# A change to a kernel

A Trainium2 kernel in Tile for eight cores. Each change is traced through the code before it is run; then its result is given, and at the end why.

## The inputs

From the reference program:

~~~python
D_MODEL = 2048
BATCH = 1
SEQ = 512
DEPTH = 1
RNN_WIDTH = D_MODEL // 2
RNN_BLOCKS = 16
RNN_BLOCK_DIM = RNN_WIDTH // RNN_BLOCKS
CONV_WIDTH = 4
LRU_C = 8.0
N_HEADS = 8
HEAD_DIM = 128
ATTN_WIDTH = N_HEADS * HEAD_DIM
IDX_HEADS = 16
IDX_DIM = 64
INDEX_TOPK_MAX = 256
Q_BLOCK = 64
D_FF = 4 * D_MODEL
NORM_EPS = 1e-6
SPLITS = (RNN_WIDTH, RNN_WIDTH, ATTN_WIDTH, ATTN_WIDTH, ATTN_WIDTH,
          IDX_HEADS * IDX_DIM, IDX_DIM, IDX_HEADS, D_MODEL, D_MODEL)
D_IN = sum(SPLITS)
SPLIT_OFFSETS = tuple(int(o) for o in np.cumsum(SPLITS)[:-1])
kernel_name = 'hybrid_rglru_dsa_gated_block'
_drawn_inputs = setup_float32
def setup_float32(seed: int = 0) -> dict:
    key = jax.random.key(0)
    ks = jax.random.split(key, 20)
    f32 = jnp.float32
    def nrm(k, shape, fan_in):
        return jax.random.normal(k, shape, f32) * (fan_in ** -0.5)
    x = jax.random.normal(ks[0], (BATCH, SEQ, D_MODEL), f32)
    norm_mix_g = 1.0 + 0.02 * jax.random.normal(ks[1], (DEPTH, D_MODEL), f32)
    w_in = nrm(ks[2], (DEPTH, D_MODEL, D_IN), D_MODEL)
    conv_w = nrm(ks[3], (DEPTH, CONV_WIDTH, RNN_WIDTH), CONV_WIDTH)
    conv_b = 0.02 * jax.random.normal(ks[4], (DEPTH, RNN_WIDTH), f32)
    w_rg_r = nrm(ks[5], (DEPTH, RNN_BLOCKS, RNN_BLOCK_DIM, RNN_BLOCK_DIM), RNN_BLOCK_DIM)
    b_rg_r = 0.02 * jax.random.normal(ks[6], (DEPTH, RNN_WIDTH), f32)
    w_rg_i = nrm(ks[7], (DEPTH, RNN_BLOCKS, RNN_BLOCK_DIM, RNN_BLOCK_DIM), RNN_BLOCK_DIM)
    b_rg_i = 0.02 * jax.random.normal(ks[8], (DEPTH, RNN_WIDTH), f32)
    u = jax.random.uniform(ks[9], (DEPTH, RNN_WIDTH), f32, 0.9, 0.999)
    a0 = u ** (1.0 / LRU_C)
    lru_lambda = jnp.log(a0) - jnp.log1p(-a0)
    w_branch_rnn = nrm(ks[10], (DEPTH, RNN_WIDTH, D_MODEL), RNN_WIDTH)
    w_branch_attn = nrm(ks[11], (DEPTH, ATTN_WIDTH, D_MODEL), ATTN_WIDTH)
    w_out = nrm(ks[12], (DEPTH, D_MODEL, D_MODEL), D_MODEL)
    norm_mlp_g = 1.0 + 0.02 * jax.random.normal(ks[13], (DEPTH, D_MODEL), f32)
    w_mlp_up = nrm(ks[14], (DEPTH, D_MODEL, D_FF), D_MODEL)
    w_mlp_down = nrm(ks[15], (DEPTH, D_FF, D_MODEL), D_FF)
    norm_final_g = 1.0 + 0.02 * jax.random.normal(ks[16], (D_MODEL,), f32)
    return {'x': x, 'norm_mix_g': norm_mix_g, 'w_in': w_in, 'conv_w': conv_w,
            'conv_b': conv_b, 'w_rg_r': w_rg_r, 'b_rg_r': b_rg_r, 'w_rg_i': w_rg_i,
            'b_rg_i': b_rg_i, 'lru_lambda': lru_lambda, 'w_branch_rnn': w_branch_rnn,
            'w_branch_attn': w_branch_attn, 'w_out': w_out, 'norm_mlp_g': norm_mlp_g,
            'w_mlp_up': w_mlp_up, 'w_mlp_down': w_mlp_down, 'norm_final_g': norm_final_g}
def setup_float32(seed=0):
    import zlib
    import numpy as np
    out = dict(_drawn_inputs(seed))
    spreads = {}
    factors = {'b_rg_r': 48.384, 'b_rg_i': 36.994, 'norm_mlp_g': 3.154, 'norm_final_g': 8.465}
    for name, (base, spread) in spreads.items():
        noise = np.random.default_rng([zlib.crc32(name.encode()), seed]).standard_normal(out[name].shape)
        drawn = base * np.exp(spread * noise) if base else spread * noise
        out[name] = __import__('jax').numpy.asarray(drawn.astype(out[name].dtype))
    for name, factor in factors.items():
        out[name] = (out[name] * factor).astype(out[name].dtype)
    return out
def setup_inputs():
    return {k: jnp.asarray(v).astype(jnp.bfloat16) for k, v in setup_float32(0).items()}
~~~

## The kernel

This version passes the check below. Parts that the changes do not touch are left out, as marked.

~~~python
import numpy as np
import ml_dtypes
import concourse.bass as bass
from concourse import mybir
BF = mybir.dt.bfloat16
F32 = mybir.dt.float32
ALU = mybir.AluOpType
ACTF = mybir.ActivationFunctionType
AX = mybir.AxisListType
ALL = ("core_a", "core_b", "hbm")
GROUPS = [list(range(8))]
S = 512
D = 2048
KD = 16
# ... lines 15 to 17 left out
O_RX, O_RG, O_Q, O_K, O_V, O_IQ, O_IK = 0, 1024, 2048, 3072, 4096, 5120, 6144
O_GA, O_GB = 6224, 6224 + 2048
V_G, V_CW, V_CB, V_BR, V_BI, V_LAM, V_GM = 0, 16, 20, 21, 22, 23, 24
NV = 26
def input_shard_spec():
    return {
        "conv_w": (None, None, ALL),
        "conv_b": (None, ALL),
        "w_rg_r": (None, ALL, None, None),
        "b_rg_r": (None, ALL),
        "w_rg_i": (None, ALL, None, None),
        "b_rg_i": (None, ALL),
        "lru_lambda": (None, ALL),
        "w_branch_rnn": (None, None, ALL),
        "w_branch_attn": (None, None, ALL),
        "w_out": (None, None, ALL),
        "norm_mlp_g": (None, ALL),
        "w_mlp_up": (None, None, ALL),
        "w_mlp_down": (None, ALL, None),
    }
def _tables():
    bf = ml_dtypes.bfloat16
# ... lines 40 to 46 stand in the diff
    dyn = np.zeros((8, 128, 768), np.float32)
    for r in range(8):
        for half in range(2):
            key = half * 256 + np.arange(256)
            for i in range(64):
                dyn[r, half * 64 + i, :256] = np.where(key <= r * 64 + i, 0.0, NEG)
        slope = 2.0 ** -(r + 1.0)
        k = np.arange(512)
        dyn[r, 0, 256:] = slope * (k // 128) * 128
        dyn[r, 1, 256:] = slope * (k % 128)
    return const, dyn.astype(bf)
def kernel(tc, ins, outs):
# ... lines 59 to 62 left out
    dyn_d = nc.inline_tensor(dyn_np, name="dyn_tab")
    w_in = ins["w_in"]
    sync_dep = mybir.DependencyInfo(mybir.DependencyClass.Sync, mybir.DependencyReason.DATA)
    def after(inst, prev):
        if prev is not None:
            tc.add_manual_dep(inst.ins, prev.ins.name, sync_dep, reason="load gating")
    pid_s = nc.sync.partition_id()
    from contextlib import ExitStack
    es = ExitStack()
    with es:
        P = es.enter_context(tc.tile_pool(name="sb", bufs=1))
        PS = es.enter_context(tc.tile_pool(name="ps", bufs=8, space=bass.MemoryType.PSUM))
        E = mybir.EngineType
        es.enter_context(tc.manual_schedule(engines={E.PE, E.Activation, E.DVE, E.Pool}))
        def ps_tile(shape, dt=F32):
            return PS.tile(shape, dt, name="bank", tag="bank")
        def T(name, shape, dt, tag=None, bufs=1):
            return P.tile(shape, dt, name=name, tag=tag or name, bufs=bufs)
        wsrc = w_in[0].rearrange("(k p) c -> p k c", p=128)
        xsrc = ins["x"][0].rearrange("(m p) c -> p m c", p=128)
        def load_win(name, off, gate=None):
            t = T(name, [128, KD, 128], BF, tag="w4", bufs=8)
            d = nc.sync.dma_start(out=t[:], in_=wsrc[:, :, bass.ds(pid_s * 128 + off, 128)])
            after(d, gate)
            return t
        def load_gate(name, off, gate=None):
            t = T(name, [128, KD, 256], BF, tag="w8", bufs=2)
            d = nc.sync.dma_start(out=t[:], in_=wsrc[:, :, bass.ds(pid_s * 256 + off, 256)])
            after(d, gate)
            return t
        cst = T("cst", [128, 576], BF)
        vec = T("vec", [32, 128], BF)
        xown = T("xown", [64, D], BF, tag="s4", bufs=2)
        w_ikw = T("w_ikw", [128, KD, 80], BF, tag="w8", bufs=2)
# ... lines 97 to 102 stand in the diff
        stackI = cst[:, 256:320]
        gsel_b = cst[:, 320:448]
        ones2 = cst[0:2, 448:576]
        nc.scalar.dma_start(out=vec[V_CW:V_CW + 4], in_=ins["conv_w"][0])
        nc.scalar.dma_start(out=vec[V_CB:V_CB + 1], in_=ins["conv_b"][:, :])
        nc.scalar.dma_start(out=vec[V_BR:V_BR + 1], in_=ins["b_rg_r"][:, :])
        nc.scalar.dma_start(out=vec[V_BI:V_BI + 1], in_=ins["b_rg_i"][:, :])
        nc.scalar.dma_start(out=vec[V_LAM:V_LAM + 1], in_=ins["lru_lambda"][:, :])
# ... lines 111 to 116 stand in the diff
        iqG = T("iqG", [128, 8, 128], BF)
# ... lines 118 to 127 stand in the diff
            s = cc.sems[nsem[0]]
            nsem[0] += 1
            inc = cc.remote_dma_broadcast_einops(dst, src, remote_sem=s, **kw)
            return s, inc
        def recv(si, dst):
            cc.wait_inc(si[0], si[1], acquire=[dst])
        pre = T("w_up", [128, KD * 1024], BF, tag="w_up")
        wq_h = pre[:, 0:2048].rearrange("p (k f) -> p k f", k=KD)
        wq_l = pre[:, 2048:4096].rearrange("p (k f) -> p k f", k=KD)
        wk_h = pre[:, 4096:5376].rearrange("p (k f) -> p k f", k=KD)
        wk_l = pre[:, 5376:6656].rearrange("p (k f) -> p k f", k=KD)
        xoT = pre[:, 6656:7680].rearrange("p (k f) -> p k f", k=KD)
        for b in range(2):
            pt = ps_tile([128, 8, 64], BF)
            for kk in range(8):
                k = b * 8 + kk
                nc.tensor.transpose(pt[:, kk, :], xown[:, k * 128:(k + 1) * 128], ident[0:64, 0:64])
            nc.vector.tensor_copy(xoT[:, b * 8:b * 8 + 8, :], pt[:])
# ... lines 146 to 165 stand in the diff
            for j in range(0, KD, 4):
                gb = gcol[:, j:j + 4].unsqueeze(2).to_broadcast([128, 4, n])
                tmp = T("tmp", [128, 4, n], F32, tag="f32w", bufs=6)
# ... lines 169 to 180 stand in the diff
        nc.tensor.transpose(pv2[:, 0:NV], vec[0:NV, :], ident[0:NV, 0:NV])
        rbo = T("rbo", [128, 64], F32)
        nc.scalar.copy(rbo[:], pb[:])
        vT = T("vT", [128, NV], F32)
        nc.scalar.copy(vT[:], pv2[:, 0:NV])
        cb = vT[:, V_CB:V_CB + 1]
        rbv = rbc.rearrange("p (r f) -> p r f", r=8)
        s_rb = send(rbv, rbo[:], repeat="R p f -> S p R f")
        recv(s_rb, rbv)
        xT = T("xT", [128, KD, S], BF, tag="big_xT")
        def scale_x(k):
            nc.vector.tensor_scalar(xT[:, k, :].rearrange("p (r f) -> p r f", r=8), xr(k), gcol[:, k:k + 1], None, ALU.mult)
        ps_iq = ps_tile([128, S])
        def iq_mm(ks):
            for w in (wq_h, wq_l):
                for k in ks:
                    i = nc.tensor.matmul(ps_iq[:], lhsT=w[:, k, :], rhs=xr(k), start=(w is wq_h and k == 0), stop=(w is wq_l and k == KD - 1))
            return i
# ... lines 199 to 228 stand in the diff
        nc.vector.tensor_copy(iqT[64:128, :, 1, :], iq_v[64:128])
        nc.vector.tensor_tensor(iqT[64:128, :, 0, :], iq_v[0:64], iqT[0:64, :, 0, :], ALU.subtract)
        nc.vector.tensor_tensor(iqT[0:64, :, 1, :], iq_v[64:128], iqT[64:128, :, 1, :], ALU.subtract)
        s_iq = send(iqG[:], iqT.rearrange("p s h f -> p (s h f)"), rearrange="R p (S f) -> S p R f", sizes={"S": 8})
        recv(s_iq, iqG[:])
        for k in range(12, 16):
            scale_x(k)
        iwd = T("iwd", [128, 8, 64], BF)
        for p in range(8):
            nc.gpsimd.tensor_scalar(iwd[:, p, :], stackI, iwc[:, 1, p:p + 1], None, ALU.mult)
        def proj(w, c0=0):
            ps = ps_tile([128, S])
            first = None
            for k in range(KD):
                i = nc.tensor.matmul(ps[:], lhsT=w[:, k, c0:c0 + 128], rhs=xT[:, k, :], start=(k == 0), stop=(k == KD - 1))
                first = first or i
            return ps, first
        hb = T("hbias", [128, 2], F32)
        nc.gpsimd.tensor_scalar(hb[:], vT[:, V_BR:V_BI + 1], 0.5, None, ALU.mult)
        sp = T("sp", [128, 8], F32)
        lam = vT[:, V_LAM:V_LAM + 1]
        nc.gpsimd.tensor_scalar(sp[:, 0:1], lam, 0.0, -1.0, ALU.min, ALU.mult)
        nc.scalar.activation(sp[:, 1:2], lam, ACTF.Abs)
        nc.scalar.activation(sp[:, 2:3], sp[:, 1:2], ACTF.Exp, scale=-1.0)
        nc.scalar.activation(sp[:, 3:4], sp[:, 2:3], ACTF.Ln, bias=1.0)
        nc.gpsimd.tensor_tensor(sp[:, 4:5], sp[:, 0:1], sp[:, 3:4], ALU.add)
        c2 = T("c2", [128, 2], F32)
        nc.gpsimd.tensor_scalar(c2[:, 0:1], sp[:, 4:5], -4.0, None, ALU.mult)
        nc.gpsimd.tensor_scalar(c2[:, 1:2], sp[:, 4:5], -2.0, None, ALU.mult)
# ... lines 258 to 270 stand in the diff
        rx = T("rx", [128, 3 + S], BF)
        nc.gpsimd.memset(rx[:, 0:3], 0.0)
        nc.gpsimd.tensor_tensor(rx[:, 3:3 + S], rxu[:], rbc[:], ALU.mult)
        pr = ps_tile([128, 4])
        for m in range(4):
            nc.tensor.matmul(pr[:, m:m + 1], lhsT=rbc[0:1, m * 128:(m + 1) * 128], rhs=ones_f[0:1, 0:1], start=True, stop=True)
        rstd = T("rstd", [128, 4], F32)
        nc.scalar.copy(rstd[:], pr[:])
        ps_s = ps_tile([128, 256])
        rls = []
        def heads(p):
            for h in range(2):
                nc.tensor.matmul(ps_s[h * 64:(h + 1) * 64, :], lhsT=iwd[:, p, :], rhs=rls[p][:, h * 256:(h + 1) * 256],
                                 start=(p == 0), stop=(p == 7), skip_group_check=True)
        for p in range(8):
# ... lines 286 to 293 stand in the diff
                nc.scalar.activation(rl[:], ps_l[:], ACTF.Relu, scale=iwc[:, 2, p:p + 1])
            else:
                nc.vector.tensor_scalar(rl[:], ps_l[:], iwc[:, 2, p:p + 1], 0.0, ALU.mult, ALU.max)
            rls.append(rl)
            if p >= 2:
                heads(p - 2)
        heads(6)
        heads(7)
        score = T("score", [128, 256], F32)
        nc.vector.tensor_tensor(score[:], ps_s[:], dynt[:, 0:256], ALU.add)
        vals = T("vals", [128, 129], F32)
# ... lines 305 to 311 left out
                nc.vector.match_replace(out=work[:], in_to_replace=v8, in_values=cur[:], imm_value=-BIG)
                cur = work
        vb = T("vb", [64, 129], F32)
        nc.vector.tensor_copy(vb[:], vals[64:128, ::-1])
        mn = T("mn", [64, 129], F32)
        nc.vector.tensor_tensor(mn[:], vals[0:64, :], vb[:], ALU.min)
        thrs = T("thrs", [128, 1], F32)
        nc.vector.tensor_reduce(out=thrs[0:64, :], in_=mn[:], axis=AX.X, op=ALU.max)
        nc.vector.tensor_scalar(thrs[0:64, :], thrs[0:64, :], -1e29, None, ALU.max)
        nc.vector.tensor_copy(thrs[64:128, :], thrs[0:64, :])
# ... lines 322 to 329 stand in the diff
        ps_c = ps_tile([128, S])
        for j in range(4):
            nc.tensor.matmul(ps_c[:], lhsT=cwd[:, j, :], rhs=rx[:, j:j + S], start=(j == 0), stop=(j == 3))
        xc = T("xc", [128, S], F32, tag="f32w", bufs=6)
        nc.scalar.activation(xc[:], ps_c[:], ACTF.Identity, bias=cb)
# ... lines 335 to 341 stand in the diff
        nc.gpsimd.tensor_tensor(qT[:], qu[:], rbc[:], ALU.mult)
        ps_r = ps_tile([128, S])
        nc.tensor.matmul(ps_r[:], lhsT=bd[:, 0, :], rhs=xcb[:], start=True, stop=True)
        ps_i = ps_tile([128, S])
        nc.tensor.matmul(ps_i[:], lhsT=bd[:, 1, :], rhs=xcb[:], start=True, stop=True)
        thr = T("thr", [128, S], F32, tag="f32w", bufs=6)
        nc.scalar.activation(thr[:], ps_r[:], ACTF.Tanh, bias=hb[:, 0:1], scale=0.5)
        thi = T("thi", [128, S], F32, tag="f32w", bufs=6)
        nc.scalar.activation(thi[:], ps_i[:], ACTF.Tanh, bias=hb[:, 1:2], scale=0.5)
        Tz = T("Tz", [128, S], F32, tag="f32w", bufs=6)
# ... lines 352 to 367 stand in the diff
            for k in range(KD):
# ... lines 369 to 384 stand in the diff
        mT = T("mT", [128, 4, 64], BF)
# ... lines 386 to 425 stand in the diff
            nk = (qc + 1) * 128
            a = ps_a[qc] = ps_tile([128, S])
            nc.tensor.matmul(a[:, :nk], lhsT=qT[:, qc * 128:(qc + 1) * 128], rhs=kT[:, :nk], start=True, stop=False)
            for kc in range(qc + 1):
                nc.tensor.matmul(a[:, kc * 128:(kc + 1) * 128], lhsT=maskG[:, kc, qc * 128:(qc + 1) * 128], rhs=negI,
                                 start=False, stop=False, skip_group_check=True)
            nc.tensor.matmul(a[:, :nk], lhsT=ones2, rhs=al[:, :nk], start=False, stop=True)
            nm = T("nm", [128, 1], F32, tag="nm", bufs=4)
            nc.vector.tensor_reduce(out=nm[:], in_=a[:, :nk], axis=AX.X, op=ALU.max, negate=True)
            pe = T("pe", [128, S], BF, tag="pe", bufs=2)
            sm = T("sm", [128, 1], F32, tag="sm", bufs=4)
            nc.scalar.activation(pe[:, :nk], a[:, :nk], ACTF.Exp, bias=nm[:], accum_out=sm[:])
            rs = T("rs", [128, 1], F32, tag="rs", bufs=4)
            nc.vector.reciprocal(rs[:], sm[:])
            nc.vector.tensor_scalar(pe[:, :nk], pe[:, :nk], rs[:], None, ALU.mult)
            pn[qc] = pe
        def att_b(qc):
            ps_t = ps_tile([128, 4, 128], BF)
            for kc in range(qc + 1):
                nc.tensor.transpose(ps_t[:, kc, :], pn[qc][:, kc * 128:(kc + 1) * 128], ident)
            t = pT[qc] = T("pT", [128, 4, 128], BF, tag="pT", bufs=2)
            nc.scalar.copy(t[:, :qc + 1, :], ps_t[:, :qc + 1, :])
        def att_c(qc):
            h = qc // 2
            if qc % 2 == 0:
                ps_y[h] = ps_tile([128, 256])
            for kc in range(qc + 1):
                nc.tensor.matmul(ps_y[h][:, (qc % 2) * 128:(qc % 2 + 1) * 128], lhsT=vt[:, kc, :], rhs=pT[qc][:, kc, :],
                                 start=(kc == 0), stop=(kc == qc))
        def att_send(h):
            ybT = T(f"ybT{h}", [128, 256], BF)
# ... lines 457 to 517 stand in the diff
            hb_, pst = [], []
            for mm in range(2):
                m = 2 * h + mm
                ps_h = ps_tile([128, 256])
                for k in range(KD):
                    g_o = nc.tensor.matmul(ps_h[:], lhsT=mG[h][:, k // 2, k % 2, mm * 128:(mm + 1) * 128], rhs=w_oh[k // 8][:, k % 8, :],
                                           start=(k == 0), stop=(k == KD - 1))
                hbf = T("hbf", [128, 256], BF, tag="hbf", bufs=2)
                nc.vector.scalar_tensor_tensor(hbf[:], ps_h[:], 0.5, xres[:, m, :], ALU.mult, ALU.add)
                nc.vector.scalar_tensor_tensor(hrow[:, m, :], ps_h[:], 0.5, xres[:, m, :], ALU.mult, ALU.add)
                hb_.append(hbf)
                jk = T("jk", [128, 256], BF, tag="jk")
                nc.scalar.activation(jk[:], hrow[:, m, :], ACTF.Square, accum_out=ssl[:, m:m + 1])
            for mm in range(2):
                ps_t = ps_tile([128, 2, 128], BF)
                for t in range(2):
                    nc.tensor.transpose(ps_t[:, t, :], hb_[mm][:, t * 128:(t + 1) * 128], ident)
                nc.vector.tensor_scalar(hT[:, 0, mm * 128:(mm + 1) * 128], ps_t[:, 0, :], vT[:, V_GM:V_GM + 1], None, ALU.mult)
# ... lines 536 to 553 stand in the diff
        cc = cm3.__enter__()
# ... lines 555 to 562 stand in the diff
        r2 = T("r2", [128, 4], F32)
        for h in range(2):
            nc.vector.tensor_reduce(out=ssm[:, 2 * h:2 * h + 2], in_=ssG[h].rearrange("p r m -> p m r"), axis=AX.X, op=ALU.add)
        nc.vector.tensor_scalar(ssm[:], ssm[:], 1.0 / D, EPS, ALU.mult, ALU.add)
        nc.vector.reciprocal(r2[:], ssm[:])
        actT = T("actT", [128, 8, S], BF, tag="w8", bufs=2)
        part2 = T("part2", [128, 2, D], BF, tag="w8", bufs=2)
        def up(h, f):
# ... lines 571 to 581 stand in the diff
                nc.tensor.matmul(pd[:], lhsT=actT[:, f, m * 128:(m + 1) * 128], rhs=w_dn[f][:, c * 512:(c + 1) * 512],
                                 start=(f == 0), stop=(f == 7))
            part = part2[:, m % 2]
            if c % 2 == 0:
                nc.vector.tensor_scalar(part[:, c * 512:(c + 1) * 512], pd[:], r2[:, m:m + 1], None, ALU.mult)
# ... lines 587 to 600 stand in the diff
            ps_n = ps_tile([128, 1])
            nc.tensor.matmul(ps_n[:], lhsT=gself[:], rhs=sf[:], start=True, stop=True)
            sd = T("sd", [128, 1], F32, tag="sd", bufs=2)
            nc.scalar.activation(sd[:], ps_n[:], ACTF.Sqrt, bias=eps_t[:], scale=1.0 / D)
            rf = T("rf", [128, 1], F32, tag="rf", bufs=2)
            nc.vector.reciprocal(rf[:], sd[:])
            ob = T("ob", [128, 256], BF, tag="ob", bufs=2)
# ... lines 608 to 632 stand in the diff
~~~

## The check

Each version is built for the chip and then run in the instruction-level simulator with its race detector on. The run must end, and the outputs must be finite and agree with the reference within bounds. A version can fail by a data race, a semaphore race, a deadlock, NaN or inf, wrong values, a read of memory that it has not written, or a refusal by the build. The simulator fills memory that was never written with NaN and refuses most reads of bytes that still belong to an earlier tile. Tile gives a tile its slot at its first write; tiles of one tag take their slots in the order in which the code first writes them, while other ready work may be reordered; a deadlock over slots is found when the kernel is built. The race detector takes semaphore waits and drains, with what follows from them, as order. Queue order serves between TensorE's matmuls and transposes, except in the row-tile case below; on another engine it does not order a compute instruction's write after an earlier compute instruction's read, whatever the distance. It also counts as data races, when nothing orders them, two engines on one PSUM bank and 32-partition quadrant, reads included; two matmuls from different row tiles of one tiling mode into one bank and quadrant; and two Pool instructions in which different Q7 cores both read or both write the same 16 partitions, the cores being counted from each operand's start partition. A wait on an engine's compute instruction covers its earlier compute instructions. Most reads of SBUF or PSUM bytes last written under another tensor's name are refused, padding included.

## Change 1, to the kernel above

~~~diff
--- before.py
+++ after.py
@@ -40,7 +40,7 @@
     p = np.arange(128)
     ident = (p[:, None] == p[None, :]).astype(np.float32)
     stack = (p[:, None] % 64 == np.arange(64)[None, :]).astype(np.float32)
-    gsel = (p[:, None] % 16 == p[None, :] % 16).astype(np.float32)
+    gsel = (p[:, None] // 8 == p[None, :] // 8).astype(np.float32)
     ones2 = np.zeros((128, 128), np.float32)
     ones2[:2] = 1.0
     const = np.concatenate([ident, NEG * ident, stack, gsel, ones2], axis=1).astype(bf)
@@ -97,6 +97,7 @@
         nc.scalar.dma_start(out=cst[:], in_=const_d[:, :])
         nc.scalar.dma_start(out=vec[V_G:V_G + 16], in_=ins["norm_mix_g"][0].rearrange("(k p) -> k p", p=128))
         nc.sync.dma_start(out=xown[:], in_=ins["x"][0, bass.ds(pid_s * 64, 64), :])
+        nc.sync.dma_start(out=w_ikw[:], in_=wsrc[:, :, O_IK:O_IK + 80])
         w_iq = load_win("w_iq", O_IQ)
         ident = cst[:, 0:128]
         negI = cst[:, 128:256]
@@ -111,6 +112,8 @@
         nc.scalar.dma_start(out=vec[V_GM:V_GM + 2], in_=ins["norm_mlp_g"][0].rearrange("(k p) -> k p", p=128))
         eps_t = T("eps_t", [128, 1], F32)
         nc.gpsimd.memset(eps_t[:], EPS)
+        bd = T("bd", [128, 2, 128], BF)
+        nc.gpsimd.memset(bd[:], 0.0)
         ones_f = T("ones_f", [64, 128], F32)
         nc.gpsimd.memset(ones_f[:], 1.0)
         xraw = T("xraw", [128, 2, 8, 8, 64], BF, tag="big_x")
@@ -118,10 +121,7 @@
         ikG = T("ikG", [128, 2, S], BF)
         rbc = T("rbc", [128, S], F32)
         maskG = T("maskG", [128, 4, S], BF)
-        yG = T("yG", [128, 2, 8 * S], BF, tag="y16")
-        yaG = yG[:, 0].rearrange("p (r f) -> p r f", r=8)
-        ybG = [yG[:, 1, h * 2048:(h + 1) * 2048].rearrange("p (r f) -> p r f", r=8) for h in range(2)]
-        cm1 = tc.collective(replica_groups=GROUPS, sems=9, shared_outs=[t[:] for t in [xraw, iqG, ikG, rbc, maskG, yG]])
+        cm1 = tc.collective(replica_groups=GROUPS, sems=6, shared_outs=[t[:] for t in [xraw, iqG, ikG, rbc, maskG]])
         cc = cm1.__enter__()
         nsem = [0]
         def send(dst, src, **kw):
@@ -146,20 +146,28 @@
             s = send(xraw[:, b].rearrange("p r k f -> p r (k f)"), xoT[:, b * 8:b * 8 + 8, :].rearrange("p k f -> p (k f)"),
                      repeat="R p f -> S p R f")
             recv(s, xraw[:, b].rearrange("p r k f -> p r (k f)"))
-            if b == 0:
-                nc.sync.dma_start(out=w_ikw[:], in_=wsrc[:, :, O_IK:O_IK + 80])
-        w_rx = load_win("w_rx", O_RX)
+        ident_f = T("ident_f", [64, 64], F32)
+        g_x = nc.gpsimd.tensor_copy(ident_f[:], ident[0:64, 0:64])
+        w_rx = load_win("w_rx", O_RX, g_x)
+        w_rg = load_win("w_rg", O_RG)
+        dynt = T("dynt", [128, 768], BF)
+        nc.sync.dma_start(out=dynt[:], in_=dyn_d[bass.ds(pid_s, 1), :, :].rearrange("o p f -> p (o f)"))
+        for i, wn in enumerate(["w_rg_r", "w_rg_i"]):
+            for b in range(2):
+                nc.sync.dma_start(out=bd[b * 64:(b + 1) * 64, i, b * 64:(b + 1) * 64], in_=ins[wn][0, b])
         def xr(k):
             return xraw[:, k // 8, :, k % 8, :]
         pv = ps_tile([128, 32], BF)
         nc.tensor.transpose(pv[:, 0:16], vec[0:16, :], ident[0:16, 0:16])
         gcol = T("gcol", [128, 16], F32)
         nc.vector.tensor_copy(gcol[:], pv[:, 0:16])
-        ident_f = T("ident_f", [64, 64], F32)
-        nc.gpsimd.tensor_copy(ident_f[:], ident[0:64, 0:64])
-        jo = T("junk", [128, D], BF, tag="w8", bufs=2)
         sso = T("sso", [64, 4], F32)
-        nc.scalar.activation(jo[0:64, :], xown[:], ACTF.Square, accum_out=sso[:, 0:1])
+        ps_g = ps_tile([64, 64])
+        for k in range(KD):
+            nc.tensor.matmul(ps_g[:], lhsT=xoT[:, k, :], rhs=xoT[:, k, :], start=(k == 0), stop=(k == KD - 1))
+        gdg = T("gdg", [64, 64], F32)
+        nc.vector.tensor_tensor(gdg[:], ps_g[:], ident[0:64, 0:64], ALU.mult)
+        nc.vector.tensor_reduce(out=sso[:, 0:1], in_=gdg[:], axis=AX.X, op=ALU.add)
         nc.scalar.activation(sso[:, 1:2], sso[:, 0:1], ACTF.Sqrt, bias=eps_t[0:64, :], scale=1.0 / D)
         nc.vector.reciprocal(sso[:, 2:3], sso[:, 1:2])
         def split(w, hi, lo, n, engs):
@@ -169,12 +177,35 @@
                 engs[j // 4].tensor_tensor(tmp[:], w[:, j:j + 4, :], gb, ALU.mult)
                 nc.scalar.copy(hi[:, j:j + 4, :], tmp[:])
                 yield lambda j=j, tmp=tmp: nc.vector.tensor_tensor(lo[:, j:j + 4, :], tmp[:], hi[:, j:j + 4, :], ALU.subtract)
-        for lo_op in list(split(w_iq, wq_h, wq_l, 128, [nc.vector, nc.gpsimd, nc.vector, nc.gpsimd])):
+        ik_lo = list(split(w_ikw, wk_h, wk_l, 80, [nc.vector] * 4))
+        for lo_op in ik_lo:
+            lo_op()
+        iq_lo = list(split(w_iq, wq_h, wq_l, 128, [nc.vector, nc.gpsimd, nc.vector, nc.gpsimd]))
+        for lo_op in iq_lo:
             lo_op()
         dg = T("dg", [64, 64], F32)
         nc.gpsimd.tensor_scalar(dg[:], ident[0:64, 0:64], sso[:, 2:3], None, ALU.mult)
-        for lo_op in list(split(w_ikw, wk_h, wk_l, 80, [nc.vector] * 4)):
-            lo_op()
+        ps_o = ps_tile([64, 80])
+        for i in range(2 * KD):
+            w = wk_h if i < KD else wk_l
+            nc.tensor.matmul(ps_o[:], lhsT=xoT[:, i % KD, :], rhs=w[:, i % KD, :], start=(i == 0), stop=(i == 2 * KD - 1))
+        ikr = T("ikr", [64, 128], F32)
+        nc.vector.tensor_scalar(ikr[:, 0:64], ps_o[:, 0:64], sso[:, 2:3], None, ALU.mult)
+        nc.vector.tensor_scalar(ikr[:, 64:128], ps_o[:, 0:64], sso[:, 2:3], None, ALU.mult)
+        ps_ik = ps_tile([128, 64])
+        nc.tensor.transpose(ps_ik[:], ikr[:], ident_f[:])
+        ikT = T("ikT", [128, 2, 64], BF)
+        nc.scalar.copy(ikT[:, 0, :], ps_ik[:])
+        nc.vector.tensor_tensor(ikT[:, 1, :], ps_ik[:], ikT[:, 0, :], ALU.subtract)
+        iwc = T("iwc", [128, 3, 8], F32)
+        iw_v = ps_o[:, 64:80].rearrange("p (a b) -> p a b", b=2)
+        nc.vector.tensor_copy(iwc[0:64, 0, :], iw_v[:, :, 0])
+        nc.vector.tensor_copy(iwc[64:128, 0, :], iw_v[:, :, 1])
+        s_ik = send(ikG[:], ikT[:], repeat="R p t f -> S p t (R f)")
+        recv(s_ik, ikG[:])
+        nc.gpsimd.tensor_scalar(iwc[:, 1, :], iwc[:, 0, :], 0.0, 2.0, ALU.is_ge, ALU.mult)
+        nc.gpsimd.tensor_scalar(iwc[:, 1, :], iwc[:, 1, :], -1.0, None, ALU.add)
+        nc.gpsimd.tensor_tensor(iwc[:, 2, :], iwc[:, 0, :], iwc[:, 1, :], ALU.mult)
         pb = ps_tile([128, 64])
         nc.tensor.matmul(pb[:], lhsT=ones_f[:], rhs=dg[:], start=True, stop=True)
         pv2 = ps_tile([128, 32], BF)
@@ -199,30 +230,9 @@
         iq_mm(range(0, 8))
         for k in range(8):
             scale_x(k)
-        ps_o = ps_tile([64, 80])
-        for i in range(2 * KD):
-            w = wk_h if i < KD else wk_l
-            nc.tensor.matmul(ps_o[:], lhsT=xoT[:, i % KD, :], rhs=w[:, i % KD, :], start=(i == 0), stop=(i == 2 * KD - 1))
-        ikr = T("ikr", [64, 128], F32)
-        nc.vector.tensor_scalar(ikr[:, 0:64], ps_o[:, 0:64], sso[:, 2:3], None, ALU.mult)
-        nc.vector.tensor_scalar(ikr[:, 64:128], ps_o[:, 0:64], sso[:, 2:3], None, ALU.mult)
         g_iq = iq_mm(range(8, 16))
-        ps_ik = ps_tile([128, 64])
-        nc.tensor.transpose(ps_ik[:], ikr[:], ident_f[:])
-        iwc = T("iwc", [128, 3, 8], F32)
-        iw_v = ps_o[:, 64:80].rearrange("p (a b) -> p a b", b=2)
-        nc.vector.tensor_copy(iwc[0:64, 0, :], iw_v[:, :, 0])
-        nc.vector.tensor_copy(iwc[64:128, 0, :], iw_v[:, :, 1])
         for k in range(8, 12):
             scale_x(k)
-        ikT = T("ikT", [128, 2, 64], BF)
-        nc.scalar.copy(ikT[:, 0, :], ps_ik[:])
-        nc.vector.tensor_tensor(ikT[:, 1, :], ps_ik[:], ikT[:, 0, :], ALU.subtract)
-        s_ik = send(ikG[:], ikT[:], repeat="R p t f -> S p t (R f)")
-        recv(s_ik, ikG[:])
-        nc.gpsimd.tensor_scalar(iwc[:, 1, :], iwc[:, 0, :], 0.0, 2.0, ALU.is_ge, ALU.mult)
-        nc.gpsimd.tensor_scalar(iwc[:, 1, :], iwc[:, 1, :], -1.0, None, ALU.add)
-        nc.gpsimd.tensor_tensor(iwc[:, 2, :], iwc[:, 0, :], iwc[:, 1, :], ALU.mult)
         iqT = T("iqT", [128, 8, 2, 64], BF, tag="s2")
         iq_v = ps_iq.rearrange("p (s f) -> p s f", s=8)
         nc.scalar.copy(iqT[0:64, :, 0, :], iq_v[0:64])
@@ -258,13 +268,6 @@
         cwd = T("cwd", [128, 4, 128], BF)
         for j in range(4):
             nc.gpsimd.tensor_scalar(cwd[:, j, :], ident, vT[:, V_CW + j:V_CW + j + 1], None, ALU.mult)
-        bd = T("bd", [128, 2, 128], BF)
-        nc.gpsimd.memset(bd[:], 0.0)
-        dynt = T("dynt", [128, 768], BF)
-        nc.sync.dma_start(out=dynt[:], in_=dyn_d[bass.ds(pid_s, 1), :, :].rearrange("o p f -> p (o f)"))
-        for i, wn in enumerate(["w_rg_r", "w_rg_i"]):
-            for b in range(2):
-                nc.sync.dma_start(out=bd[b * 64:(b + 1) * 64, i, b * 64:(b + 1) * 64], in_=ins[wn][0, b])
         ps_rx, g_rx = proj(w_rx)
         rxu = T("rxu", [128, S], F32, tag="f32w", bufs=6)
         nc.scalar.copy(rxu[:], ps_rx[:])
@@ -286,8 +289,8 @@
             ps_l = ps_tile([128, S])
             i = nc.tensor.matmul(ps_l[:], lhsT=iqG[:, p, :], rhs=ikG[:, 0, :], start=True, stop=False)
             if p == 0:
-                w_rg = load_win("w_rg", O_RG, i)
                 w_q = load_win("w_q", O_Q, i)
+                w_k = load_win("w_k", O_K, i)
             nc.tensor.matmul(ps_l[:], lhsT=iqG[:, p, :], rhs=ikG[:, 1, :], start=False, stop=True)
             rl = T("rl", [128, S], BF, tag="rl", bufs=3)
             if p % 2 == 0:
@@ -322,8 +325,8 @@
         um = T("um", [128, 256], BF)
         nc.vector.tensor_scalar(um[:], score[:], thrs[:], None, ALU.is_lt)
         ps_rg, g_rg = proj(w_rg)
-        w_k = load_win("w_k", O_K, g_rg)
         w_v = load_win("w_v", O_V, g_rg)
+        w_ga = load_gate("w_ga", O_GA, g_rg)
         rgu = T("rgu", [128, S], F32, tag="f32w", bufs=6)
         nc.scalar.copy(rgu[:], ps_rg[:])
         nc.gpsimd.tensor_tensor(rgu[:], rgu[:], rbc[:], ALU.mult)
@@ -335,7 +338,32 @@
         xcb = T("xcb", [128, S], BF)
         nc.gpsimd.tensor_copy(xcb[:], xc[:])
         ps_q, g_q = proj(w_q)
-        w_ga = load_gate("w_ga", O_GA, g_q)
+        w_up = T("w_up", [128, 2, KD, 512], BF)
+        upsrc = ins["w_mlp_up"][0].rearrange("(k p) c -> p k c", p=128)
+        wosrc = ins["w_out"][0].rearrange("(k p) c -> p k c", p=128)
+        dnsrc = ins["w_mlp_down"][0].rearrange("(f p) c -> p f c", p=128)
+        w_dn, w_oh, n_up = [], [], [0]
+        def load_up(n, g):
+            for i in range(n_up[0], n_up[0] + n):
+                h, k = i // 4, i % 4 * 4
+                after(nc.sync.dma_start(out=w_up[:, h, k:k + 4, :], in_=upsrc[:, k:k + 4, h * 512:h * 512 + 512]), g)
+            n_up[0] += n
+        def load_dn(g):
+            f = len(w_dn)
+            t = T("w_dn", [128, D], BF, tag="w4", bufs=8)
+            after(nc.sync.dma_start(out=t[:], in_=dnsrc[:, f, :]), g)
+            w_dn.append(t)
+        def load_wo(g):
+            kh = len(w_oh)
+            t = T("w_o", [128, 8, 256], BF, tag="w4", bufs=8)
+            after(nc.sync.dma_start(out=t[:], in_=wosrc[:, kh * 8:kh * 8 + 8, :]), g)
+            w_oh.append(t)
+        def load_br(name, src, g):
+            t = T(name, [128, 8, 256], BF, tag="w4", bufs=8)
+            after(nc.sync.dma_start(out=t[:], in_=ins[src][0].rearrange("(k p) c -> p k c", p=128)), g)
+            return t
+        w_gb = load_gate("w_gb", O_GB, g_q)
+        w_brr = load_br("w_brr", "w_branch_rnn", g_q)
         qu = T("qu", [128, S], F32, tag="f32w", bufs=6)
         nc.scalar.activation(qu[:], ps_q[:], ACTF.Copy, scale=128.0 ** -0.5)
         qT = T("qT", [128, S], BF)
@@ -352,16 +380,25 @@
         nc.scalar.activation(Tz[:], thr[:], ACTF.Tanh, bias=c2[:, 1:2], scale=c2[:, 1:2])
         at = thr
         nc.scalar.activation(at[:], thr[:], ACTF.Exp, bias=c2[:, 0:1], scale=c2[:, 0:1])
-        nc.gpsimd.tensor_scalar(Tz[:], Tz[:], 0.0, -0.25, ALU.min, ALU.mult)
         u1 = thi
-        nc.gpsimd.tensor_scalar(u1[:], thi[:], 1.0, None, ALU.add)
+        nc.scalar.activation(u1[:], thi[:], ACTF.Identity, bias=1.0)
         nc.gpsimd.tensor_tensor(u1[:], u1[:], xc[:], ALU.mult)
+        ap1 = T("ap1", [128, S], F32, tag="f32w", bufs=6)
+        nc.scalar.activation(ap1[:], at[:], ACTF.Identity, bias=1.0)
+        nc.gpsimd.tensor_tensor(u1[:], u1[:], ap1[:], ALU.mult)
+        sq, gl = Tz, rgu
+        nc.scalar.activation(sq[:], Tz[:], ACTF.Relu, scale=-0.25)
+        nc.scalar.activation(gl[:], rgu[:], ACTF.Gelu_apprx_tanh)
         ps_k, g_k = proj(w_k)
-        w_gb = load_gate("w_gb", O_GB, g_k)
+        w_bra = load_br("w_bra", "w_branch_attn", g_k)
+        load_wo(g_k)
+        load_wo(g_k)
         ku = T("ku", [128, S], F32, tag="f32w", bufs=6)
         nc.scalar.copy(ku[:], ps_k[:])
         kT = T("kT", [128, S], BF)
         nc.gpsimd.tensor_tensor(kT[:], ku[:], rbc[:], ALU.mult)
+        nc.scalar.activation(sq[:], sq[:], ACTF.Sqrt)
+        nc.gpsimd.tensor_tensor(u1[:], u1[:], sq[:], ALU.mult)
         ps_v = ps_tile([128, 4, 128])
         g_v = None
         for m in range(4):
@@ -369,16 +406,12 @@
                 i = nc.tensor.matmul(ps_v[:, m, :], lhsT=xT[:, k, m * 128:(m + 1) * 128], rhs=w_v[:, k, :],
                                      start=(k == 0), stop=(k == KD - 1))
                 g_v = g_v or i
+        xres = T("xres", [128, 4, 256], BF, tag="s2")
+        after(nc.sync.dma_start(out=xres[:], in_=xsrc[:, :, bass.ds(pid_s * 256, 256)]), g_v)
+        load_up(1, g_v)
         vt = T("vt", [128, 4, 128], BF)
         for m in range(4):
             nc.scalar.activation(vt[:, m, :], ps_v[:, m, :], ACTF.Copy, scale=rstd[:, m:m + 1])
-        sq, gl = Tz, rgu
-        nc.scalar.activation(gl[:], rgu[:], ACTF.Gelu_apprx_tanh)
-        nc.scalar.activation(sq[:], Tz[:], ACTF.Sqrt)
-        ap1 = T("ap1", [128, S], F32, tag="f32w", bufs=6)
-        nc.gpsimd.tensor_scalar(ap1[:], at[:], 1.0, None, ALU.add)
-        nc.gpsimd.tensor_tensor(u1[:], u1[:], ap1[:], ALU.mult)
-        nc.gpsimd.tensor_tensor(u1[:], u1[:], sq[:], ALU.mult)
         ps_m = ps_tile([128, 2, 128], BF)
         for j in range(2):
             nc.tensor.transpose(ps_m[:, j, :], um[:, j * 128:(j + 1) * 128], ident)
@@ -386,40 +419,37 @@
         nc.vector.tensor_copy(mT.rearrange("p (h j) q -> p j h q", h=2), ps_m.rearrange("p j (h q) -> p j h q", h=2))
         s_m = send(maskG[:], mT[:], repeat="R p k q -> S p k (R q)")
         recv(s_m, maskG[:])
+        cm1.__exit__(None, None, None)
+        yG = T("yG", [128, 2, 8 * S], BF, tag="y16")
+        yaG = yG[:, 0].rearrange("p (r f) -> p r f", r=8)
+        ybG = [yG[:, 1, h * 2048:(h + 1) * 2048].rearrange("p (r f) -> p r f", r=8) for h in range(2)]
+        mGt = T("mGt", [128, 2, 8, 2, 256], BF, tag="big_x")
+        mG = [mGt[:, h] for h in range(2)]
+        cm1 = tc.collective(replica_groups=GROUPS, sems=5, shared_outs=[yG[:], mGt[:]])
+        cc = cm1.__enter__()
+        nsem[0] = 0
         hs = T("hs", [128, S], F32, tag="f32w", bufs=6)
         nc.vector.tensor_tensor_scan(hs[:], at[:], u1[:], 0.0, ALU.mult, ALU.add)
         yaT = T("yaT", [128, S], BF)
         nc.gpsimd.tensor_tensor(yaT[:], hs[:], gl[:], ALU.mult)
         s_ya = send(yaG, yaT[:], repeat="R p f -> S p R f")
         recv(s_ya, yaG)
-        tg = []
-        def gate(w, gi, t):
-            ps_g, g_g = proj(w, t * 128)
-            gf = T("gf", [128, S], F32, tag="f32w", bufs=6)
-            nc.vector.tensor_tensor(gf[:], ps_g[:], rbc[:], ALU.mult)
-            tgt = T(f"tg{gi}{t}", [128, S], BF)
-            nc.scalar.activation(tgt[:], gf[:], ACTF.Tanh, scale=0.5)
-            tg.append(tgt)
-            return g_g
-        w_up = T("w_up", [128, KD, 1024], BF)
-        upsrc = ins["w_mlp_up"][0].rearrange("(k p) c -> p k c", p=128)
-        wosrc = ins["w_out"][0].rearrange("(k p) c -> p k c", p=128)
-        dnsrc = ins["w_mlp_down"][0].rearrange("(f p) c -> p f c", p=128)
-        w_brr = T("w_brr", [128, 8, 256], BF, tag="w4", bufs=8)
-        w_bra = T("w_bra", [128, 8, 256], BF, tag="w4", bufs=8)
-        w_oh = [T("w_o", [128, 8, 256], BF, tag="w4", bufs=8) for _ in range(2)]
-        xres = T("xres", [128, 4, 256], BF, tag="s2")
-        w_dn = []
-        def load_up(i, g):
-            after(nc.sync.dma_start(out=w_up[:, 2 * i:2 * i + 2, :], in_=upsrc[:, 2 * i:2 * i + 2, :]), g)
-        def load_dn(g):
-            f = len(w_dn)
-            t = T("w_dn", [128, D], BF, tag="w4", bufs=8)
-            after(nc.sync.dma_start(out=t[:], in_=dnsrc[:, f, :]), g)
-            w_dn.append(t)
-        g = gate(w_ga, 0, 0)
-        after(nc.sync.dma_start(out=w_brr[:], in_=ins["w_branch_rnn"][0].rearrange("(k p) c -> p k c", p=128)), g)
-        after(nc.sync.dma_start(out=w_bra[:], in_=ins["w_branch_attn"][0].rearrange("(k p) c -> p k c", p=128)), g)
+        tg = [T(f"tg{i}", [128, S], BF) for i in range(4)]
+        def gate(w, gi, t, cs):
+            n = cs.stop - cs.start
+            ps_g = ps_tile([128, n])
+            first = None
+            for k in range(KD):
+                i = nc.tensor.matmul(ps_g[:], lhsT=w[:, k, t * 128:(t + 1) * 128], rhs=xT[:, k, cs], start=(k == 0), stop=(k == KD - 1))
+                first = first or i
+            gf = T("gf", [128, n], F32, tag="f32w", bufs=6)
+            nc.vector.tensor_tensor(gf[:], ps_g[:], rbc[:, cs], ALU.mult)
+            nc.scalar.activation(tg[2 * gi + t][:, cs], gf[:], ACTF.Tanh, scale=0.5)
+            return first
+        ALLC, H0, H1 = slice(0, 512), slice(0, 256), slice(256, 512)
+        HS = [H0, H1]
+        g = gate(w_ga, 0, 0, ALLC)
+        load_up(2, g)
         al = dynt[0:2, 256:768]
         ps_a, pn, pT, ps_y = {}, {}, {}, {}
         def att_a(qc):
@@ -457,61 +487,61 @@
             nc.vector.tensor_copy(ybT[:], ps_y[h][:])
             s = send(ybG[h], ybT[:], repeat="R p f -> S p R f")
             recv(s, ybG[h])
+        mA = {}
+        def br_rnn(t, h):
+            ps_b = ps_tile([128, 256])
+            for k in range(8):
+                nc.tensor.matmul(ps_b[:], lhsT=w_brr[:, k, t * 128:(t + 1) * 128], rhs=yaG[:, k, HS[h]], start=(k == 0), stop=(k == 7))
+            m1 = mA[t, h] = T("m1", [128, 256], F32, tag="f32w", bufs=6)
+            nc.vector.scalar_tensor_tensor(m1[:], tg[t][:, HS[h]], 1.0, ps_b[:], ALU.add, ALU.mult)
+        def br_attn(h):
+            mT2 = T(f"mx{h}", [128, 2, 256], BF)
+            for t in range(2):
+                ps_b = ps_tile([128, 256])
+                for k in range(8):
+                    nc.tensor.matmul(ps_b[:], lhsT=w_bra[:, k, t * 128:(t + 1) * 128], rhs=ybG[h][:, k, :], start=(k == 0), stop=(k == 7))
+                m2 = T("m2", [128, 256], F32, tag="ru", bufs=2)
+                nc.vector.scalar_tensor_tensor(m2[:], tg[2 + t][:, HS[h]], 1.0, ps_b[:], ALU.add, ALU.mult)
+                nc.vector.tensor_tensor(mT2[:, t, :], m2[:], mA[t, h][:], ALU.add)
+            s = send(mG[h].rearrange("p r t f -> p r (t f)"), mT2.rearrange("p t f -> p (t f)"), repeat="R p f -> S p R f")
+            recv(s, mG[h].rearrange("p r t f -> p r (t f)"))
         att_a(0)
         att_a(1)
-        g = gate(w_ga, 0, 1)
-        for kh in range(2):
-            after(nc.sync.dma_start(out=w_oh[kh][:], in_=wosrc[:, kh * 8:kh * 8 + 8, :]), g)
-        after(nc.sync.dma_start(out=xres[:], in_=xsrc[:, :, bass.ds(pid_s * 256, 256)]), g)
+        g = gate(w_ga, 0, 1, ALLC)
+        load_up(2, g)
         att_b(0)
         att_b(1)
         att_a(2)
         att_c(0)
         att_c(1)
         att_send(0)
+        g = gate(w_gb, 1, 0, H0)
+        load_up(1, g)
         att_a(3)
-        g = gate(w_gb, 1, 0)
-        for i in range(4):
-            load_up(i, g)
         att_b(2)
+        g = gate(w_gb, 1, 1, H0)
+        load_up(1, g)
         att_b(3)
-        g = gate(w_gb, 1, 1)
-        for i in range(4, 8):
-            load_up(i, g)
+        br_rnn(0, 0)
+        br_rnn(1, 0)
         att_c(2)
         att_c(3)
         att_send(1)
+        br_attn(0)
+        g = gate(w_gb, 1, 0, H1)
+        gate(w_gb, 1, 1, H1)
+        br_rnn(0, 1)
+        br_rnn(1, 1)
+        br_attn(1)
         cm1.__exit__(None, None, None)
-        mGt = T("mGt", [128, 2, 8, 2, 256], BF, tag="big_x")
-        mG = [mGt[:, h] for h in range(2)]
         hGt = T("hGt", [128, 2, 8, 2, 256], BF, tag="big_xT")
         hG = [hGt[:, h] for h in range(2)]
         ssG = [T(f"ssG{h}", [128, 8, 2], F32) for h in range(2)]
         hrow = T("hrow", [128, 4, 256], F32, tag="s4", bufs=2)
         hres = T("hres", [128, 4, 256], F32, tag="s4", bufs=2)
-        cm2 = tc.collective(replica_groups=GROUPS, sems=7, shared_outs=[mGt[:], hGt[:], ssG[0][:], ssG[1][:], hres[:]])
+        cm2 = tc.collective(replica_groups=GROUPS, sems=5, shared_outs=[hGt[:], ssG[0][:], ssG[1][:], hres[:]])
         cc = cm2.__enter__()
         nsem[0] = 0
-        mA = []
-        for t in range(2):
-            ps_b = ps_tile([128, S])
-            for k in range(8):
-                nc.tensor.matmul(ps_b[:], lhsT=w_brr[:, k, t * 128:(t + 1) * 128], rhs=yaG[:, k, :], start=(k == 0), stop=(k == 7))
-            m1 = T("m1", [128, S], F32, tag="f32w", bufs=6)
-            nc.vector.scalar_tensor_tensor(m1[:], tg[t][:], 1.0, ps_b[:], ALU.add, ALU.mult)
-            mA.append(m1)
-        for h in range(2):
-            cs = slice(h * 256, h * 256 + 256)
-            mT2 = T(f"mx{h}", [128, 2, 256], BF)
-            for t in range(2):
-                ps_b = ps_tile([128, 256])
-                for k in range(8):
-                    g_b = nc.tensor.matmul(ps_b[:], lhsT=w_bra[:, k, t * 128:(t + 1) * 128], rhs=ybG[h][:, k, :], start=(k == 0), stop=(k == 7))
-                m2 = T("m2", [128, 256], F32, tag="ru", bufs=2)
-                nc.vector.scalar_tensor_tensor(m2[:], tg[2 + t][:, cs], 1.0, ps_b[:], ALU.add, ALU.mult)
-                nc.vector.tensor_tensor(mT2[:, t, :], m2[:], mA[t][:, cs], ALU.add)
-            s = send(mG[h].rearrange("p r t f -> p r (t f)"), mT2.rearrange("p t f -> p (t f)"), repeat="R p f -> S p R f")
-            recv(s, mG[h].rearrange("p r t f -> p r (t f)"))
         ssl = T("ssl", [128, 4], F32)
         for h in range(2):
             hT = T(f"hT{h}", [128, 2, 256], BF)
@@ -536,18 +566,13 @@
                 nc.scalar.activation(hT[:, 1, mm * 128:(mm + 1) * 128], ps_t[:, 1, :], ACTF.Copy, scale=vT[:, V_GM + 1:V_GM + 2])
             s = send(hG[h].rearrange("p r t f -> p r (t f)"), hT.rearrange("p t f -> p (t f)"), repeat="R p f -> S p R f")
             recv(s, hG[h].rearrange("p r t f -> p r (t f)"))
-            if h == 0:
-                for _ in range(6):
-                    load_dn(g_b)
         s = send(ssG[0][:], ssl[:, 0:2], repeat="R p f -> S p R f")
         recv(s, ssG[0][:])
         s = send(ssG[1][:], ssl[:, 2:4], repeat="R p f -> S p R f")
         recv(s, ssG[1][:])
-        s = send(hres.rearrange("p m f -> p (m f)"), hrow.rearrange("p m f -> p (m f)"), rearrange="R (S p) f -> S (R p) f", sizes={"S": 8})
+        s = send(hres.rearrange("p m f -> p (m f)"), hrow.rearrange("p m f -> p (m f)"), rearrange="R (S p) f -> S (p R) f", sizes={"S": 8})
         recv(s, hres.rearrange("p m f -> p (m f)"))
         cm2.__exit__(None, None, None)
-        for _ in range(2):
-            load_dn(g_o)
         rsG = T("rsG", [128, 4, 8, 256], BF, tag="y16")
         finG = T("finG", [128, 4, 8, 256], BF, tag="big_x")
         cm3 = tc.collective(replica_groups=GROUPS, sems=8, shared_outs=[rsG[:], finG[:]])
@@ -555,8 +580,8 @@
         nsem[0] = 0
         gfin = T("gfin", [128, 256], BF)
         gsrc = ins["norm_final_g"].rearrange("(c f) -> c f", f=256)
-        for c in range(8):
-            nc.scalar.dma_start(out=gfin[c * 16:(c + 1) * 16, :], in_=gsrc[c:c + 1, :].to_broadcast([16, 256]))
+        for c in range(16):
+            nc.scalar.dma_start(out=gfin[c * 8:(c + 1) * 8, :], in_=gsrc)
         gself = T("gself", [128, 128], F32)
         nc.gpsimd.tensor_copy(gself[:], gsel_b)
         ssm = T("ssm", [128, 4], F32)
@@ -571,11 +596,12 @@
             cs = slice(h * 256, h * 256 + 256)
             ps_u = ps_tile([128, 256])
             for k in range(KD):
-                nc.tensor.matmul(ps_u[:], lhsT=w_up[:, k, f * 128:(f + 1) * 128], rhs=hG[h][:, k // 2, k % 2, :],
+                i = nc.tensor.matmul(ps_u[:], lhsT=w_up[:, f // 4, k, f % 4 * 128:(f % 4 + 1) * 128], rhs=hG[h][:, k // 2, k % 2, :],
                                  start=(k == 0), stop=(k == KD - 1))
             ru = T("ru", [128, 256], F32, tag="ru", bufs=2)
             nc.scalar.activation(ru[:], ps_u[:], ACTF.Relu)
             nc.vector.tensor_tensor(actT[:, f, cs], ru[:], ru[:], ALU.mult)
+            return i
         def down(m, c):
             pd = ps_tile([128, 512])
             for f in range(8):
@@ -587,14 +613,18 @@
             else:
                 nc.scalar.activation(part[:, c * 512:(c + 1) * 512], pd[:], ACTF.Copy, scale=r2[:, m:m + 1])
             if c == 3:
-                s = send(rsG[:, m], part, rearrange="R (S p) (c f) -> S (c p) R f", sizes={"S": 8, "c": 8})
+                s = send(rsG[:, m], part, rearrange="R (S p) (c f) -> S (p c) R f", sizes={"S": 8, "c": 8})
                 recv(s, rsG[:, m])
         def final(m):
-            ps_f = ps_tile([128, 256])
-            for r in range(8):
-                nc.tensor.matmul(ps_f[:], lhsT=ident, rhs=rsG[:, m, r, :], start=(r == 0), stop=(r == 7))
             hf = T("hf", [128, 256], F32, tag="hf", bufs=2)
-            nc.vector.tensor_tensor(hf[:], ps_f[:], hres[:, m, :], ALU.add)
+            if m < 3:
+                nc.vector.tensor_reduce(out=hf[:], in_=rsG[:, m].rearrange("p r f -> p f r"), axis=AX.X, op=ALU.add)
+                nc.vector.tensor_tensor(hf[:], hf[:], hres[:, m, :], ALU.add)
+            else:
+                ps_f = ps_tile([128, 256])
+                for r in range(8):
+                    nc.tensor.matmul(ps_f[:], lhsT=ident, rhs=rsG[:, m, r, :], start=(r == 0), stop=(r == 7))
+                nc.vector.tensor_tensor(hf[:], ps_f[:], hres[:, m, :], ALU.add)
             jk = T("jk", [128, 256], BF, tag="jk")
             sf = T("sf", [128, 1], F32, tag="sf", bufs=2)
             nc.scalar.activation(jk[:], hf[:], ACTF.Square, accum_out=sf[:])
@@ -608,25 +638,18 @@
             nc.vector.scalar_tensor_tensor(ob[:], hf[:], rf[:], gfin[:], ALU.mult, ALU.mult)
             s = send(finG[:, m], ob[:], repeat="R p f -> S p R f")
             recv(s, finG[:, m])
-            for c in range(8):
-                nc.sync.dma_start(
-                    out=out[0, m * 128:(m + 1) * 128, c * 256:(c + 1) * 256].rearrange("(r p) f -> p r f", p=16),
-                    in_=finG[c * 16:(c + 1) * 16, m, :, :])
+            nc.sync.dma_start(
+                out=out[0, m * 128:(m + 1) * 128, :].rearrange("(r p) (c f) -> (p c) r f", p=16, c=8),
+                in_=finG[:, m, :, :])
         for f in range(8):
-            up(0, f)
-        for m in range(2):
+            i = up(0, f)
+            load_dn(i)
+        for f in range(8):
+            up(1, f)
+        for m in range(4):
             for c in range(4):
                 down(m, c)
-        for f in range(8):
-            up(1, f)
-            if f == 1:
-                final(0)
-            if f == 4:
-                final(1)
-        for m in range(2, 4):
-            for c in range(4):
-                down(m, c)
-                if m == 3 and c == 2:
-                    final(2)
+                if m > 0 and c == 1:
+                    final(m - 1)
         final(3)
         cm3.__exit__(None, None, None)
~~~

### Trace

**1. The hunks in order.**
- gsel: groups of 8 neighbouring partitions instead of equal p mod 16.
- w_ikw load moved to the head. `bd`, `dynt` and `ident_f` moved up. yG leaves the first collective, whose `sems` goes from 9 to 6.
- The row sum of squares becomes a Gram matmul `ps_g` (new bank, new tile gdg).
- The ik split moves ahead of the iq split; ps_o, ikr, ikT, iwc and the ik send move ahead of pb.
- w_rg, w_q, w_k, w_v, w_ga, w_gb, w_brr, w_bra and w_o loads move (tags w4 and w8). w_up becomes [128, 2, 16, 512] with a counter `n_up`.
- u1, ap1 and Tz operations change engine and order, the gl operation only its order (tag f32w).
- A second collective holds yG and mGt with `sems=5`. The w_gb gates work on column halves. The branch matmuls move inside it.
- cm2 has 5 sems. hres, rsG, gfin and the output use the (p c) partition order.
- `up` indexes the new w_up. load_dn moves into the `up(0, f)` loop, `down` runs for all m at the end, and `final` reduces on VectorE for m < 3.

**2. Semaphore counts.** First collective: two xraw sends, then ik, rb, iq and m, which makes 6 for `sems=6`. Second: ya, two att_send and two br_attn, 5 for 5. cm2: two hG, two ssG and one hres, 5 for 5. cm3: four rsG and four finG, 8 for 8. `nsem[0] = 0` stands after each new enter. No index runs past its list.

**3. Gram matmul.** Is `ps_g` legal? lhsT and rhs are both xoT[:, k, :], [128, 64] bf16, and the output is [64, 64] fp32, 256 bytes of one bank. The diagonal entry i is the sum of squares of row i. `gdg` takes one PSUM input and one SBUF input, and the reduce goes to fp32 sso. xoT is written by the two tensor_copy calls before it. Values and operands hold.

**4. Early ik path.** wk_h and wk_l need w_ikw (DMA at the head) and gcol (copied from pv just above). ps_o runs after the four ik lo operations. ikr reads sso[:, 2:3], written by the reciprocal above. The transpose reads ident_f, now written by `g_x` above it. iwc is read on Pool after both VectorE copies. Every reader stands behind its writer.

**5. Tag w4, 8 slots.** First writes: w_iq, w_rx, w_rg, w_q, w_k, w_v, w_brr, w_bra (8). The ninth and tenth, the two w_o, can use the slots of w_iq (last read in the split) and w_rx (last read in its proj), both earlier than g_k. The eight w_dn need w_rg, w_q, w_k, w_v, the branch weights and w_o, all read before `up(0, 0)` or independently of it. No cycle. Tag w8: w_ikw, w_ga, then w_gb after ps_o's split, actT after w_ga, part2 after w_gb. Those close as well.

**6. Tag f32w, 6 slots.** At ap1 the live tiles are rgu, xc, qu, thr, thi and Tz. qu is released by the Pool multiply into qT, which stands earlier and does not need ap1. At ku, rgu, thr, thi, Tz and ap1 are live, and xc's slot opens after `u1 * xc`. hs follows the release of ap1, ku and Tz. From there at most two m1 of one half and one or two gf overlap. This does not deadlock, provided any free slot serves, which the passing order (ku while rgu is live) already needed.

**7. Partition order at the end.** hrow row S·16+p from core R goes to partition p·8+R. rsG goes to p·8+c. gfin partition 8j+c holds gain chunk c. gsel joins p//8, which is one row. Output: step for c is 256 and for p is 2048 = 8·256, so (p c) is one step of 256 over 128, and r steps 16 rows. The four layouts agree. What the remote send does with "(p R)" lies in the library; the printed lines show no fault.

**8. w_up, bytes written against bytes read.** `load_up(n, g)` loops `for i in range(n_up[0], n_up[0] + n)` with `h, k = i // 4, i % 4 * 4` and writes `w_up[:, h, k:k + 4, :]`. Full cover needs i = 0 to 7. The calls:
- `load_up(1, g_v)`: i = 0, which is h 0, k 0-3.
- After `gate(w_ga, 0, 0, ALLC)`: `load_up(2, g)`, i = 1, 2, which is h 0, k 4-11.
- After `gate(w_ga, 0, 1, ALLC)`: `load_up(2, g)`, i = 3, 4, which is h 0 k 12-15 and h 1 k 0-3.
- After `gate(w_gb, 1, 0, H0)`: `load_up(1, g)`, i = 5, h 1 k 4-7.
- After `gate(w_gb, 1, 1, H0)`: `load_up(1, g)`, i = 6, h 1 k 8-11.
- After `g = gate(w_gb, 1, 0, H1)`: the next line is `gate(w_gb, 1, 1, H1)`. No load_up stands there, though g is assigned.

The sum is 1+2+2+1+1 = 7. Is i = 7 loaded elsewhere? The rest of the diff calls only `load_dn(i)` in the `up(0, f)` loop, and the old loops `for i in range(4)` and `range(4, 8)` are removed. The left-out ranges (15-17, 59-62, 305-311) lie before load_up is defined. So w_up[:, 1, 12:16, :] has no writer.

**9. Who reads it.** `up(h, f)` runs k = 0 to 15 with `lhsT=w_up[:, f // 4, k, f % 4 * 128:...]`. For f = 0 to 3 only half 0 is read, and that is complete. For `up(0, 4)`, f // 4 = 1, and k = 12 reads w_up[:, 1, 12, 0:128], unwritten. The same happens for k = 13 to 15, for f = 5, 6, 7 and again for h = 1.

**10. What lies in those bytes.** The slot of tag w_up was earlier `pre`, [128, 16384] bf16. The gap is elements 8192 + 12·512 = 14336 to 16383. `pre` wrote only 0 to 7679 (xoT ends at 7680). So these bytes were never written by either tile; they are the simulator's fill, in a slot the earlier tile held. The read itself is the first fault; NaN in ps_u, actT and the output would follow from it if the read were let through.

**11. Remaining places.** In `final`, `tensor_reduce` over r for m < 3 writes fp32 hf from bf16 rsG in SBUF, and is ordered behind recv(rsG[:, m]). part2[:, 0] for m = 2 is written after the m = 0 send's read, which Tile tracks. mGt takes xraw's slot after the scale_x and iq_mm reads. hGt takes xT's slot after the last gate. No earlier failure appears.

**12. Weighing.** The slot and semaphore counts close. The missing eighth w_up load is certain on every schedule, met at `up(0, 4)`, k = 12. The forecast is a refused read of never-written memory, with NaN as the second form the same fault could take.

Verdict before the run: it reads memory that it has not written, or goes out of bounds (chance of passing: 3 in 100).

### Result

The version read memory that it had not written, or went out of bounds.

~~~text
concourse.bass_interp.WorkerFailure: Worker process crashed during simulation: 1 (exit code 1), 2 (exit code 1), 3 (exit code 1), 4 (exit code 1), 5 (exit code 1), 6 (exit code 1), 7 (exit code 1), 8 (exit code 1)
Worker 1 raised RuntimeError: Attempt to read data for sbuf tensor w_up_559 (id: 73) accessed memory that's uninitialized
(The other workers' errors are in this exception's `raised`, and on stderr.)
~~~

## Trying a fix

Steps 8 to 10 found this fault: the tensor w_up_559 that worker 1 names uninitialized is `w_up`, whose eighth piece, i = 7, has no load. A repair must supply that piece; the gate that assigns `g` without using it is the place that fits the other calls.

~~~diff
--- before.py
+++ after.py
@@ -530,4 +530,5 @@
         br_attn(0)
         g = gate(w_gb, 1, 0, H1)
+        load_up(1, g)
         gate(w_gb, 1, 1, H1)
         br_rnn(0, 1)
~~~

The counter stands at 7 there, so the new call writes w_up[:, 1, 12:16, :] and the eight pieces cover both halves before `up` reads them. It takes no new slot and no semaphore of the collective; its gate is an earlier matmul, so no cycle arises. What remains is a second fault hidden behind the refused read, in the down projections, the (p R) and (p c) sends, `final` or the output, none of which is shown to have run. Chance of passing: 88 in 100.

The patched version passed the check.

The run confirms that the eighth block was the gap, and the one added call cures the fault; the patched version was not run on a chip. It gives up no part of the change and orders the block behind the first matmul of `gate(w_gb, 1, 0, H1)`. Raising the count of an earlier `load_up` call would be another place. The hunks passed together, so none is proven alone.

## Why change 1 failed

The rule that decides the case comes from the code: the counts of all `load_up` calls together must reach the number of blocks into which `w_up` is cut, which is eight. Before the change `range(4)` and `range(4, 8)` named the eight blocks outright, so none could drop out.

A chip would be harmed: the matmuls would multiply whatever SBUF holds there into the outputs of f = 4 to 7 (not run).

The trace in hindsight. Steps 8, 9 and 10 decided it, and they hold. Two items of step 1 are false, without effect on the verdict: it lists `w_q` and `w_v` among the loads that move, but `w_q = load_win("w_q", O_Q, i)` and `w_v = load_win("w_v", O_V, g_rg)` are unchanged lines of the diff. Step 6 rested partly on a guess, "provided any free slot serves"; step 7 left the remote send to the library. The patched version differs from the failing one in a single added load call, so its pass settles both doubts for the simulator, along with the semaphore counts of step 2 and the slot orders of step 5. It settles nothing about the chip.

To carry over. When a load is cut into blocks issued through a running counter from scattered calls, add up the counts of all the calls and compare the covered range with every index the consumer reads.
